# A change to a kernel

A Trainium2 kernel in raw Bass. Each change is traced through the code before it is run; then its result is given, and at the end why.

## The inputs

From the reference program:

~~~python
D_MODEL = 1024
BATCH = 1
SEQ = 256
DEPTH = 2
HEAD_DIM = 64
MLA_HEADS = 8
MLA_Q_RANK = 256
MLA_KV_RANK = 128
MLA_NOPE = 64
MLA_ROPE = 32
MLA_V = 64
DSA_HEADS = 4
IDX_HEADS = 8
IDX_DIM = 32
DSA_TOPK_MAX = 256
DIL_CONFIGS = ((128, 1), (512, 4), (2048, 16))
DIL_HEADS = 4
MIX_WIDTH = (MLA_HEADS + DSA_HEADS + DIL_HEADS) * HEAD_DIM
ROPE_THETA = 500000.0
ROT_HEAD_DIMS = HEAD_DIM // 4
ROT_IDX_DIMS = IDX_DIM // 4
Q_BLOCK = 128
N_GROUPS = 4
EXPERTS_PER_GROUP = 8
TOP_K_IN_GROUP = 2
EXPERT_HIDDEN = 256
DEEPNORM_ALPHA = (2.0 * DEPTH) ** 0.25
DEEPNORM_BETA = (8.0 * DEPTH) ** -0.25
LN_EPS = 1e-5
RMS_EPS = 1e-6
NEG_INF = -1e30
IN_SPLITS = (MLA_Q_RANK, MLA_KV_RANK, MLA_ROPE,
             DSA_HEADS * HEAD_DIM, HEAD_DIM, HEAD_DIM,
             IDX_HEADS * IDX_DIM, IDX_DIM, IDX_HEADS,
             3 * len(DIL_CONFIGS) * DIL_HEADS * HEAD_DIM)
IN_COLS = sum(IN_SPLITS)
GRID_W = 64
CTX_LEN = 256
N_MIXERS = 3
D_FF = 4 * D_MODEL
GLA_HEADS = 4
def setup_inputs(seed=0):
    out = dict(first_inputs(seed))
    for name, value in second_inputs(seed + 1).items():
        if name != "x":
            out[name + "_2"] = value
    return out
def setup_inputs(seed=0):
    import zlib
    import numpy as np
    out = dict(_drawn_inputs(seed))
    spreads = {}
    factors = {'mla_q_norm': 8.0,
     'mla_kv_norm': 8.0,
     'router_group_b': 8.0,
     'router_expert_b': 7.84,
     'gla_b_a2_2': 5.053,
     'gla_norm_2': 23.309,
     'ssd_conv_b_2': 8.0,
     'ssd_d_2': 8.0,
     'ssd_norm_2': 27.277}
    for name, (base, spread) in spreads.items():
        noise = np.random.default_rng([zlib.crc32(name.encode()), seed]).standard_normal(out[name].shape)
        drawn = base * np.exp(spread * noise) if base else spread * noise
        out[name] = __import__('jax').numpy.asarray(drawn.astype(out[name].dtype))
    for name, factor in factors.items():
        out[name] = (out[name] * factor).astype(out[name].dtype)
    return out
~~~

## The kernel

This version passes the check below. Parts that the changes do not touch are left out, as marked.

~~~python
import math
from contextlib import ExitStack
import numpy as np
import concourse.bass as bass
from concourse import mybir
F32 = mybir.dt.float32
F32R = mybir.dt.float32r
I32 = mybir.dt.int32
ALU = mybir.AluOpType
ACT = mybir.ActivationFunctionType
AX = mybir.AxisListType.X
P = 128
D = 1024
KT = D // P
SEQ = 256
# ... lines 16 to 27 left out
CHUNK = 512
N_IN = -(-IN_COLS // CHUNK)
# ... lines 30 to 59 left out
    for half in (HALF_M, HALF_H, HALF_I):
# ... lines 61 to 81 left out
class Ring:
# ... lines 83 to 86 left out
    def plan(self, key, bank):
        self.at[key] = (bank, self.uses[bank])
        self.uses[bank] += 1
    def bank(self, key):
        return self.at[key][0]
    def claim(self, eng, key, l=0, step=0):
        b, i = self.at[key]
        eng.wait_ge(self.empty[b], l * self.uses[b] + (i + 1) + step)
    def filled(self, eng, key, l=0, step=0):
        b, i = self.at[key]
        eng.wait_ge(self.full[b], l * self.uses[b] + (i + 2) + step)
    def read(self, eng, key, l=0, step=0):
        b, i = self.at[key]
        eng.wait_ge(self.empty[b], l * self.uses[b] + (i + 2) + step)
    def fill_done(self, ins, key):
        ins.then_inc(self.full[self.at[key][0]], 1)
    def read_done(self, ins, key):
        ins.then_inc(self.empty[self.at[key][0]], 1)
def plan_block1(full, empty):
    r = Ring(full, empty)
    keys = []
# ... lines 108 to 156 left out
def block1(nc, io, c, XA, dram_ada):
    X = XA[:, 0:TT, :]
    with ExitStack() as ctx:
        place = [ctx]
        def sb(name, shape, dt=F32):
            return place[0].enter_context(nc.sbuf_tensor(name, shape, dt))
        def sem(name):
            return ctx.enter_context(nc.semaphore(name))
        ident, tab = c["ident"], c["tab"]
        bank = c["banks"]
# ... lines 167 to 180 left out
        RC = sb("RC", [P, MC_COLS])
# ... lines 182 to 184 left out
        WD = sb("WD", [P, 2, KT, CHUNK])
# ... lines 186 to 233 left out
        landed = [sem(f"a_{k}_weights_landed") for k in pieces]
# ... lines 235 to 280 left out
        def chunk_src(l, n, half):
# ... lines 282 to 285 left out
            if n == N_IN:
                flat = WD[:, n % 2, :, :].rearrange("p k n -> p (k n)")
# ... lines 288 to 301 left out
        def _(sp):
# ... lines 303 to 307 left out
            with sp.Fori(0, DEPTH, 1) as l:
# ... lines 309 to 317 left out
                def load(q, k, ids, on):
                    sp.wait_ge(used[k], l * QUADS + (TURN_OF[q] + 1))
                    for part in range(1 if k == 2 and q >= MQ else 2):
                        if q < MQ:
                            g0, g1 = (2 * part, 2 * part + 2) if k == 2 else (0, 4)
                            src, dst = piece(k, part, l * NEXP + (4 * q + g0), g0, g1)
                            sp.dma_start(dst, src).then_inc(landed[k], 16)
                        else:
                            for g in range(4):
                                src, dst = piece(k, part, l * NEXP + ids[g], g, g + 1)
                                sp.dma_start(dst, src, cond=on[g]).then_inc(landed[k], 16)
# ... lines 329 to 399 left out
        def _(pe):
            pe.wait_ge(start, 1)
            def turn(l, key, blocks, step=P):
# ... lines 403 to 491 left out
            def ranks(l):
# ... lines 493 to 496 left out
                before, ones = RC[:, MC_LT:MC_LT + P], RC[:, MC_ONE:MC_ONE + P]
# ... lines 498 to 503 left out
            def gather(l, j):
                pe.wait_ge(selg_rdy, l * PAIRS + (GATHERS.index(j) + 1))
# ... lines 506 to 517 left out
            def weights_landed(l, k, i):
                per = 64 if k == 2 else 128
                done = [q for q in TURN_OF if TURN_OF[q] <= TURN_OF[i]]
                pe.wait_ge(landed[k], l * (32 * MQ + per * (QUADS - MQ)) + sum(32 if q < MQ else per for q in done))
# ... lines 522 to 547 left out
            def rows(l):
# ... lines 549 to 591 left out
            with pe.Fori(0, DEPTH, 1) as l:
# ... lines 593 to 609 left out
                flat = WD[:, N_IN % 2, :, :].rearrange("p k n -> p (k n)")
# ... lines 611 to 677 left out
                before = None
                for a, o in STEPS_E:
# ... lines 680 to 686 left out
                    before = a
                    if o is not None:
                        down(l, o)
                        combine(l, a)
                        before = o
# ... lines 692 to 695 left out
        def _(act):
            act.wait_ge(start, 1)
            def copy(l, key, dst, src, func=ACT.Copy):
                r.filled(act, key, l)
                r.read_done(nc.scalar.activation(dst, src, func), key)
# ... lines 701 to 731 left out
            with act.Fori(0, DEPTH, 1) as l:
# ... lines 733 to 801 left out
                def high_rows(l, t):
                    act.wait_ge(x_ready, 2 * TT * l + TT + t + 1)
                    nc.scalar.activation(XH[:, t], X[:, t, :].rearrange("p (n k) -> p k n", k=KT), ACT.Copy).then_inc(xh_done, 1)
# ... lines 805 to 827 left out
                def turned(q):
                    key = ("hT", q)
                    copy(l, key, H[q // MQ][:], bank[r.bank(key)][:, 0:2 * P].rearrange("p (f n) -> p f n", f=2))
# ... lines 831 to 853 left out
        def _(v):
# ... lines 855 to 894 left out
            def soften(l, u):
# ... lines 896 to 898 left out
                m0 = 0 if t == 0 else P
# ... lines 900 to 1000 left out
            with v.Fori(0, DEPTH, 1) as l:
# ... lines 1002 to 1035 left out
                def index_span(t):
                    m0, n = (0, P) if t == 0 else (P, 2 * P)
# ... lines 1038 to 1065 left out
                for u in range(12):
# ... lines 1067 to 1084 left out
                    if u == 9:
# ... lines 1086 to 1089 left out
                        nc.vector.tensor_tensor(DW[:, 0], bc(DW[:, 2, :, 0, :], 2, 3),
                                                MX[:, 4:10, :].rearrange("p (g t) h -> p t g h", g=3), ALU.subtract).then_inc(dilm, 1)
# ... lines 1092 to 1123 left out
                nc.vector.tensor_tensor(RT[:, 1, :, 0:GROUPS], lg, bc(ST[:, 28:30], 2, GROUPS), ALU.subtract).then_inc(rexp_in, 1)
# ... lines 1125 to 1137 left out
                nc.vector.tensor_tensor(ST[:, 18:20], ST[:, 28:30], ST[:, 16:18], ALU.subtract).then_inc(rexp_in, 1)
# ... lines 1139 to 1193 left out
def setup(nc, io, c, X):
    ident, snake, ramp, tab = c["ident"], c["snake"], c["ramp"], c["tab"]
    with ExitStack() as ctx:
        def sb(name, shape, dt=F32):
            return ctx.enter_context(nc.sbuf_tensor(name, shape, dt))
# ... lines 1199 to 1205 left out
        loaded = ctx.enter_context(nc.semaphore("setup_loaded"))
        reduced = ctx.enter_context(nc.semaphore("setup_reduced"))
        cleared = ctx.enter_context(nc.semaphore("setup_cond_cleared"))
# ... lines 1209 to 1254 left out
def constants(nc, ctx):
    def sb(name, shape):
        return ctx.enter_context(nc.sbuf_tensor(name, shape, F32))
# ... lines 1258 to 1261 left out
SLOTS = 2
NEGCLAMP = 43.0
GH, GK, GV, GR = 4, 128, 256, 16
# ... lines 1265 to 1276 left out
        self.src, self.width, self.last = src, width, last
# ... lines 1278 to 1291 left out
def plan_block2(full, empty):
    r = Ring(full, empty)
    keys = []
    def turned(tag):
        return [("uT", tag, k) for k in range(KT)]
    def split(tag, nt):
        return [("uT", tag, s, j) for s in range(nt // 2) for j in range(4)]
    def plan_ffn(i):
        nt = 4 if i == 0 else 2
        sums = 0
        for kind, b, *rest in mlp_steps():
            if kind == "f1":
                r.plan(("f1", i, 4 * b + rest[0]), rest[0] % (2 if nt == 4 else 4))
            elif rest[1] == 1 and (nt == 4 or b == NB - 1):
# ... lines 1306 to 1312 stand in the diff
        return [(what, n, t) for t in ts]
    def head_pre(h):
        return [("kT", h, z) for z in range(2)] + [("A", h, z) for z in range(2)]
    def head_states(h):
# ... lines 1317 to 1326 stand in the diff
    plan_ffn(0)
    r.plan(("cw",), 0)
    for (s, j), b in zip(((s, j) for s in range(2) for j in range(4)), (0, 1, 6, 7, 2, 3, 4, 5)):
        r.plan(("uT", "m1", s, j), b)
    keys = [("dt",), ("dtT",)]
# ... lines 1332 to 1347 left out
    for g in range(SG_):
# ... lines 1349 to 1353 left out
        if g >= 1:
            r.plan(("yT", g - 1), 2)
    r.plan(("yT", SG_ - 1), 2)
    r.plan(("rms",), 4)
    keys = [("sy", n, t) for n in range(2) for t in range(2)] + split("f1", 2)
    for n, k in enumerate(keys):
# ... lines 1360 to 1365 stand in the diff
        return w[r0:r0 + D, c0:c1].rearrange("(k p) n -> p k n", p=P)
    out = {}
    def add(key, src, last):
        out[key] = Stage(src, src.shape[2], last)
    def ffn(i):
        nt = 4 if i == 0 else 2
        for q, (kind, b, *rest) in enumerate(mlp_steps()):
            if q % 4 == 0:
                split = 64 * i + q + 4
# ... lines 1375 to 1381 left out
    for what, c0 in (("gv", 2 * GDK), ("gg", 2 * GDK + GDV)):
# ... lines 1383 to 1407 left out
def block2(nc, io, c, XA, dram_cum, dram_ada):
    with ExitStack() as ctx:
        def sb(name, shape, dt=F32):
            return ctx.enter_context(nc.sbuf_tensor(name, shape, dt))
        def sem(name):
            return ctx.enter_context(nc.semaphore(name))
        ident, snake, bank = c["ident"], c["snake"], c["banks"]
# ... lines 1415 to 1420 stand in the diff
        LNP = sb("LNP", [P, 2, D])
        NEGM = sb("NEGM", [P, 2, P])
# ... lines 1423 to 1432 left out
        ARENA = 26624
        with ExitStack() as mlp:
            def ml(name, shape, dt=F32R):
                return mlp.enter_context(nc.sbuf_tensor(name, shape, dt))
            UH = ml("UH", [P, KT, 2 * SEQ])
            WPH = [ml(f"WPH{q}", [P, 1024]) for q in range(PIECES)]
            UL = ml("UL", [P, KT, 2 * SEQ])
# ... lines 1440 to 1444 left out
        with ExitStack() as conv:
            for name, n in (("ahead_of_XHI", 14336), ("XHI", 4096), ("ahead_of_PHI", 5120), ("PHI", 3072)):
                part = conv.enter_context(nc.sbuf_tensor(name, [P, n], F32R))
# ... lines 1448 to 1453 stand in the diff
            a = cur[0]
            cur[0] += n
            assert cur[0] <= ARENA, cur[0]
            return A_[:, a:a + n]
        QD = carve(2048).rearrange("p (h n) -> p h n", h=GH)
        KD = carve(2048).rearrange("p (h n) -> p h n", h=GH)
# ... lines 1460 to 1467 left out
        S = carve(512).rearrange("p (z n) -> p z n", z=2)
# ... lines 1469 to 1472 left out
        AT = A_[0:2 * GR, 20480:20992]
        WA2 = A_[0:2 * GR, 20992:22016].rearrange("p (z n) -> p z n", z=2)
        LSG = V.rearrange("p t n -> p (t n)").rearrange("p (h n) -> p h n", h=GH)
        def entering(h, s):
# ... lines 1477 to 1483 stand in the diff
        XTOK = carve(8192).rearrange("p (t n) -> p t n", t=4)
        BTOK = carve(2048).rearrange("p (t g n) -> p t g n", t=2, g=SG_)
# ... lines 1486 to 1491 left out
        DTL = A_[0:2 * SH, 21760:22272]
        XW = MB[:, :, 1, :].rearrange("p b (t n) -> p b t n", t=2)
        o = 18432
        PRE = A_[:, o:o + 1040].rearrange("p (b s n) -> p b s n", b=2, s=2)
        ACC = A_[:, o + 1040:o + 2064].rearrange("p (b s n) -> p b s n", b=2, s=2)
        XD = A_[:, o + 2064:o + 3088].rearrange("p (b n) -> p b n", b=2)
# ... lines 1498 to 1503 stand in the diff
        WST = sb("WST", [P, 2, 64])
        EC = sb("EC", [P, 2, 64])
# ... lines 1506 to 1512 left out
        number = {k: n for n, k in enumerate(order)}
        landed = [sem(f"b_weights_landed{s}") for s in range(SLOTS)]
# ... lines 1515 to 1518 left out
        ul_done = sem("b_x_low_part")
        conv_hi, conv_lo = sem("b_conv_weights_high"), sem("b_conv_weights_low")
        x_low = sem("b_mixer_x_low")
# ... lines 1522 to 1524 left out
        w2_in = sem("b_gla_small")
# ... lines 1526 to 1540 left out
        x_rdy = sem("b_x_ready")
# ... lines 1542 to 1554 left out
        ec_in, ec_out = sem("b_cum_ready"), sem("b_cum_exp")
        xw_rdy = sem("b_state_inputs")
        seg_rdy, seg_exp = sem("b_segments"), sem("b_segments_exp")
# ... lines 1558 to 1563 stand in the diff
        def piece_src(i, q):
            kind, b, *rest = STEPS_F[q]
            slot = number[(kind, i, b)] % SLOTS
            if kind == "f1":
                return W[:, slot, :, rest[0] * P:(rest[0] + 1) * P]
            return rows_view(slot)[:, 2 * rest[1]:2 * rest[1] + 2, rest[0] * CHUNK:(rest[0] + 1) * CHUNK]
# ... lines 1570 to 1572 left out
        def piece_used(eng, i, q):
# ... lines 1574 to 1579 left out
            else:
                eng.wait_ge(sum_used, silent.index((i, q)) + 1)
# ... lines 1582 to 1585 left out
        def _(sp):
# ... lines 1587 to 1589 left out
            for n, key in enumerate(order):
                if n >= SLOTS:
                    old = order[n - SLOTS]
                    if chunks[old].last is None:
                        sp.wait_ge(part_done, partial.index(old) + 1)
# ... lines 1595 to 1598 left out
                for half in range(2):
# ... lines 1600 to 1605 left out
                    sp.dma_start(dst, src).then_inc(landed[n % SLOTS], 16)
        @block.gpsimd
        def _(pool):
# ... lines 1609 to 1613 left out
            def ln_load(i, j):
                n = 2 * i + j
                if n:
                    pool.wait_ge(gained, n)
                pool.dma_start(LNP[:, 0, :], io["ln_g_2"][i, j, :].partition_broadcast(P)).then_inc(ln_in, 16)
                pool.dma_start(LNP[:, 1, :], io["ln_b_2"][i, j, :].partition_broadcast(P)).then_inc(ln_in, 16)
            def gains_load(i):
                if i:
                    pool.wait_ge(x_rdy, X_LN[1])
# ... lines 1623 to 1638 stand in the diff
                pool.dma_start(CVR[k:k + 1, :], io["ssd_conv_w_2"][0, k:k + 1, :]).then_inc(conv_in, 16)
            pool.dma_start(CVR[5:6, :], io["ssd_conv_b_2"][0:1, :]).then_inc(conv_in, 16)
            pool.dma_start(DROW[:, 0, :], io["ssd_dt_bias_2"].rearrange("a z h -> a (z h)")[0, :].partition_broadcast(P)).then_inc(ssd_in, 16)
# ... lines 1642 to 1660 left out
        def _(pe):
            pe.wait_ge(start, 1)
            def weights(key):
                n = number[key]
                pe.wait_ge(landed[n % SLOTS], 32 * (n // SLOTS + 1))
                return W[:, n % SLOTS]
            def mm(key, cols, lhs, rhs, start=True, stop=True, rows=P):
                return nc.tensor.matmul(bank[r.bank(key)][0:rows, cols[0]:cols[1]], lhs, rhs, start=start, stop=stop)
            def turn(key, j, src):
# ... lines 1670 to 1672 left out
            def turned(tag, src, nt, snaked, ready=None):
                for k in range(KT):
                    key = ("uT", tag, k)
                    r.claim(pe, key)
                    if ready is not None:
                        ready(k)
                    for t in range(nt):
                        if snaked and t < 2:
                            last = mm(key, (t * P, (t + 1) * P), src(t, k), snake[:])
                        else:
                            last = turn(key, t, src(t, k))
                    r.fill_done(last, key)
            def x_tile(t, k):
# ... lines 1686 to 1692 stand in the diff
                        for k in (2 * j, 2 * j + 1):
                            for t in (2 * s, 2 * s + 1):
                                c = 2 * (k % 2) + t % 2
                                if snaked and t < 2:
                                    last = mm(key, (c * P, (c + 1) * P), x_tile(t, k), snake[:])
                                else:
                                    last = turn(key, c, x_tile(t, k))
                        r.fill_done(last, key)
            def out_tile(t, k):
                return OT[:, k // 2, t, (k % 2) * P:(k % 2 + 1) * P]
            def await_turned(tag):
                for k in range(KT):
                    r.read(pe, ("uT", tag, k))
            def across(key, w, m, n0, n1, rows=P):
                r.claim(pe, key)
                for k in range(KT):
                    last = mm(key, (0, n1 - n0), w[:, k, m[0]:m[1]], UT[:, k, n0:n1], k == 0, k == KT - 1, rows=m[1] - m[0])
                r.fill_done(last, key)
            def along(key, w, t, width):
                r.claim(pe, key)
                for k in range(KT):
                    last = mm(key, (0, width), UT[:, k, t * P:(t + 1) * P], w[:, k, 0:width], k == 0, k == KT - 1)
                r.fill_done(last, key)
            def ffn(i, nt, before):
                turned_x(f"f{i}", nt, False, before)
                for q, (kind, b, *rest) in enumerate(STEPS_F):
                    pe.wait_ge(lo_done, 64 * i + q + 1)
                    wh, wl = piece_view(WPH, q), piece_view(WPL, q)
                    if kind == "f1":
                        key = ("f1", i, 4 * b + rest[0])
                        r.claim(pe, key)
                        for k in range(KT):
                            if q == 0 and k % 2 == 0:
                                pe.wait_ge(ul_done, 8 * i + (4 if nt == 4 else 0) + k // 2 + 1)
# ... lines 1727 to 1730 left out
                    n, kp = rest
# ... lines 1732 to 1735 left out
                    for t in range(nt):
# ... lines 1737 to 1740 left out
                        for k in range(2):
                            tok = slice(t * P, (t + 1) * P)
                            hh, hl = HH[b % 2][:, 2 * kp + k, tok], HL[b % 2][:, 2 * kp + k, tok]
                            for z, (a, x) in enumerate(((hh, wh), (hh, wl), (hl, wh))):
                                last = nc.tensor.matmul(bank[r.bank(key)][:, :], a, x[:, k, :], start=first and k == 0 and z == 0,
                                                        stop=last_block and kp == 1 and k == 1 and z == 2, skip_group_check=True)
                        if last_block and kp == 1:
# ... lines 1748 to 1760 stand in the diff
            for h in range(GH):
                for z in range(2):
                    key = ("gl", h, z)
# ... lines 1764 to 1776 stand in the diff
                    key = ("kT", h, z)
                    r.claim(pe, key)
                    for ch in range(4):
                        last = turn(key, ch, HAT[:, h % 2, z, 1, ch * P:(ch + 1) * P])
                    r.fill_done(last, key)
                for z in range(2):
                    key = ("A", h, z)
                    r.claim(pe, key)
                    for ch in range(4):
                        sl = slice(ch * P, (ch + 1) * P)
                        last = mm(key, (ch * P, (ch + 1) * P), HAT[:, h % 2, z, 1, sl], HAT[:, h % 2, z, 0, sl])
                    r.fill_done(last, key)
            STEPS = ((2, 3), (3, 2), (0, 1))
            def head_states(h):
                vcol = slice(h * GV, (h + 1) * GV)
                for z in range(2):
                    r.read(pe, ("kT", h, z))
                for n in range(3):
                    key = ("kvs", h, n)
                    r.claim(pe, key)
                    for z in range(2):
                        ch = STEPS[n][z]
                        last = mm(key, (z * GV, (z + 1) * GV), KTOK[:, h % 2, z, ch, :], V[:, ch, vcol])
                    r.fill_done(last, key)
            enter = {(3, 0): 0, (0, 0): 1, (1, 0): 2, (2, 1): 0, (1, 1): 1, (0, 1): 2}
            def head_out(h):
                vcol = slice(h * GV, (h + 1) * GV)
                pe.wait_ge(am_rdy, h + 1)
                pe.wait_ge(st_rdy, h + 1)
                for s in range(2):
                    key = ("go", h, s)
                    r.claim(pe, key)
                    for j in range(2):
                        ch = 2 * s + j
                        cols = (j * GV, (j + 1) * GV)
                        terms = [(AM[:, h % 2, ch * P:(ch + 1) * P], V[:, ch, vcol])]
                        for z in range(2):
                            if (ch, z) in enter:
                                terms.append((HAT[:, h % 2, z, 0, ch * P:(ch + 1) * P], entering(h, enter[(ch, z)])[:, z, :]))
                        for q, (a, b) in enumerate(terms):
                            last = mm(key, cols, a, b, q == 0, q == len(terms) - 1)
                    r.fill_done(last, key)
            part("gv", 0, range(4))
# ... lines 1820 to 1851 stand in the diff
            r.claim(pe, key)
            for m in range(NX + 2 * SG_):
                last = nc.tensor.transpose(bank[r.bank(key)][:, 6 * m:6 * m + 6], CVR[:, m * P:(m + 1) * P], ident[0:6, 0:6])
            r.fill_done(last, key)
            turned_x("m1", 4, True, X_LN[0])
# ... lines 1857 to 1860 left out
            for k in range(KT):
                if k % 2 == 0:
                    pe.wait_ge(x_low, 4 + k // 2 + 1)
# ... lines 1864 to 1894 left out
            for m in range(NX + 2 * SG_ + 1):
                if m == CUM_AT:
                    sums()
                if m < NX + 2 * SG_:
                    key = ("sc", m)
                    pe.wait_ge(conv_lo, m + 1)
                    hi = PHI[:, m % 3]
                    lo = WLO[:, number[("sc", m // 4)] % SLOTS, :, (m % 4) * P:(m % 4 + 1) * P]
# ... lines 1903 to 1960 left out
            def out_part(n, c2):
                w = weights(("sy", n, c2))
                for t in range(2):
# ... lines 1964 to 1966 left out
                    for k in range(KT):
                        kk = c2 * KT + k
# ... lines 1969 to 1999 left out
        def _(act):
            act.wait_ge(start, 1)
            def copy(key, dst, src, func=ACT.Copy, **kw):
                r.filled(act, key)
                r.read_done(nc.scalar.activation(dst, src, func, **kw), key)
            def turned(tag, nt, lay, kind):
                for k in range(KT):
                    key = ("uT", tag, k)
                    b = bank[r.bank(key)]
                    r.filled(act, key)
                    if kind is None:
                        last = nc.scalar.activation(UT[:, k, 0:nt * P], b[:, 0:nt * P], ACT.Copy)
                    else:
                        for s in range(nt // 2):
                            last = nc.scalar.activation(UT[:, k, s * SEQ:(s + 1) * SEQ], b[:, s * SEQ:(s + 1) * SEQ], ACT.Identity,
                                                        bias=acols[:, lay, kind, k, s:s + 1], scale=acols[:, lay, kind + 1, k, s:s + 1])
                    r.read_done(last, key)
            def split(tag, s, lay, kind, high):
                for j in range(4):
                    key = ("uT", tag, s, j)
                    r.filled(act, key)
                    for k in (2 * j, 2 * j + 1):
                        last = nc.scalar.activation(high[:, k, s * SEQ:(s + 1) * SEQ], bank[r.bank(key)][:, (k % 2) * SEQ:(k % 2 + 1) * SEQ],
                                                    ACT.Identity, bias=acols[:, lay, kind, k, s:s + 1], scale=acols[:, lay, kind + 1, k, s:s + 1])
                    last.then_inc(high_done, 1)
            def high_parts(i, q0, q1):
                for q, (kind, b, *rest) in tuple(enumerate(STEPS_F))[q0:q1]:
                    if q % 4 == 0:
                        n = number[(kind, i, b)]
                        act.wait_ge(landed[n % SLOTS], 32 * (n // SLOTS + 1))
                    if q >= PIECES:
                        piece_used(act, i, q - PIECES)
                    nc.scalar.activation(piece_view(WPH, q), piece_src(i, q), ACT.Copy).then_inc(hi_done, 1)
            def std(n, a, b):
# ... lines 2034 to 2040 stand in the diff
                nc.scalar.activation(LSG[:, h, :], LSG[:, h, :], ACT.Exp)
            act.drain()
            for h in range(GH):
# ... lines 2044 to 2051 left out
            def key_turns(h):
                for z in range(2):
# ... lines 2054 to 2056 left out
                    copy(key, KTOK[:, h % 2, z], bank[r.bank(key)][:, :].rearrange("p (c n) -> p c n", c=4))
            def part(what, n, ts):
                dst, func = (V, ACT.Copy) if what == "gv" else (G, ACT.Silu)
                for t in ts:
# ... lines 2061 to 2088 stand in the diff
                for t in (2 * s, 2 * s + 1):
                    std(SQ_LN[0] + t, t, t + 1)
                split("f0", s, 0, 2, UH)
            high_parts(0, PIECES, len(STEPS_F))
            copy(("cw",), CW, bank[r.bank(("cw",))][:, 0:192].rearrange("p (m k) -> p m k", k=6))
# ... lines 2094 to 2097 left out
            act.wait_ge(landed[n % SLOTS], 32 * (n // SLOTS + 1))
            nc.scalar.activation(PHI[:, 2, :, 0:2 * SH], W[:, n % SLOTS, :, 0:2 * SH], ACT.Copy).then_inc(dt_hi, 1)
            split("m1", 1, 1, 0, XHI)
            def conv_high(m):
                n = number[("sc", m // 4)]
                if m % 4 == 0:
                    act.wait_ge(landed[n % SLOTS], 32 * (n // SLOTS + 1))
                if m >= 2:
                    r.filled(act, ("sc", m - 3) if m >= 3 else ("dt",))
                nc.scalar.activation(PHI[:, m % 3], W[:, n % SLOTS, :, (m % 4) * P:(m % 4 + 1) * P], ACT.Copy).then_inc(conv_hi, 1)
# ... lines 2108 to 2126 left out
            for m in range(NX + 2 * SG_ + 1):
# ... lines 2128 to 2135 left out
                if m >= 1:
# ... lines 2137 to 2144 left out
                    elif q < NX + SG_:
                        nc.scalar.activation(BDL[:, q - NX, :], acc[:, 0, :], ACT.Silu, bias=bias)
                        nc.scalar.activation(XD[:, q % 2, SEQ:2 * SEQ], acc[:, 1, :], ACT.Silu, bias=bias).then_inc(xd_rdy, 1)
# ... lines 2148 to 2219 left out
        def _(v):
# ... lines 2221 to 2230 left out
            def normalize(nsq, t0, t1):
# ... lines 2232 to 2235 left out
                for t in range(t0, t1):
                    nc.vector.tensor_scalar(XA[:, t, :], XA[:, t, :], MV[:, t, 0:1], ST[:, 32 + t:33 + t],
                                            ALU.subtract, ALU.mult).then_inc(x_rdy, 1)
# ... lines 2239 to 2243 left out
            def lows(tag, s, lay, kind, high, low, done, first):
                sl = slice(s * SEQ, (s + 1) * SEQ)
                for j in range(4):
                    key = ("uT", tag, s, j)
                    v.wait_ge(high_done, first + 4 * s + j + 1)
                    for k in (2 * j, 2 * j + 1):
                        nc.vector.tensor_scalar(UT[:, k, sl], bank[r.bank(key)][:, (k % 2) * SEQ:(k % 2 + 1) * SEQ],
                                                acols[:, lay, kind + 1, k, s:s + 1], acols[:, lay, kind, k, s:s + 1], ALU.mult, ALU.add)
                    v.drain().then_inc(r.empty[r.bank(key)], 1)
                    nc.vector.tensor_tensor(low[:, 2 * j:2 * j + 2, sl], UT[:, 2 * j:2 * j + 2, sl], high[:, 2 * j:2 * j + 2, sl].bitcast(F32),
                                            ALU.subtract).then_inc(done, 1)
            def residual(name, args, nt, a, nsq, scale=None, between=None):
                v.wait_ge(mb_in, 64 if name == "gy" else 96)
# ... lines 2257 to 2284 left out
            def low_part(i, q):
                v.wait_ge(hi_done, 64 * i + q + 1)
                nc.vector.tensor_tensor(piece_view(WPL, q), piece_src(i, q), piece_view(WPH, q).bitcast(F32),
                                        ALU.subtract).then_inc(lo_done, 1)
            def ffn(i, nt):
# ... lines 2290 to 2319 left out
                for q, (kind, b, *rest) in enumerate(STEPS_F):
# ... lines 2321 to 2326 left out
                    if kind == "f1":
                        hidden(b, rest[0])
                    elif rest[1] == 1:
# ... lines 2330 to 2335 stand in the diff
                for z in range(2):
                    key = ("gl", h, z)
                    r.filled(v, key)
                    r.read_done(nc.vector.tensor_scalar(LG[:, h, z, :], bank[r.bank(key)][:, :], GB2[:, z * GH + h:z * GH + h + 1],
# ... lines 2340 to 2390 left out
            def attn_mask(h):
                am = AM[:, h % 2].rearrange("p (c n) -> p c n", c=4)
                tmp = LG[:, h, 0, :].rearrange("p (c n) -> p c n", c=4)
                for z, dst in ((0, am), (1, tmp)):
                    key = ("A", h, z)
                    r.filled(v, key)
                    r.read_done(nc.vector.tensor_tensor(dst, bank[r.bank(key)][:, :].rearrange("p (c n) -> p c n", c=4),
                                                        bc(TRI[:, z, :], 1, 4), ALU.mult), key)
                v.drain()
                nc.vector.tensor_tensor(am, am, tmp, ALU.add).then_inc(am_rdy, 1)
# ... lines 2401 to 2467 left out
            head_cums(3)
            squares(1)
# ... lines 2470 to 2477 stand in the diff
            normed(0)
            head_taken(2)
            gains(1)
            head_taken(3)
            squares(2)
# ... lines 2483 to 2488 stand in the diff
                nc.vector.tensor_tensor(FOLD[:], scale, bc(GCOL[:, n, 1, :], 2, 2), ALU.mult)
                v.drain()
# ... lines 2491 to 2494 left out
            def gy_between(n, t):
                if n == 0 and t == 3:
# ... lines 2497 to 2511 stand in the diff
            def conv_low(m):
                w = (slice(None), number[("sc", m // 4)] % SLOTS, slice(None), slice((m % 4) * P, (m % 4 + 1) * P))
                v.wait_ge(conv_hi, m + 1)
                nc.vector.tensor_tensor(WLO[w], W[w], PHI[:, m % 3].bitcast(F32), ALU.subtract).then_inc(conv_lo, 1)
# ... lines 2516 to 2632 left out
            nc.vector.tensor_tensor(UT[:, :, 0:SEQ], XLO[:, :, 0:SEQ].bitcast(F32), XHI[:, :, 0:SEQ].bitcast(F32), ALU.add).then_inc(x_whole, 1)
# ... lines 2634 to 2651 left out
            v.drain()
            def sy_between(n, t):
                if n == 1 and t == 0:
# ... lines 2655 to 2661 stand in the diff
_FIRST = ["x", "positions", "w_in", "mla_q_norm", "mla_kv_norm", "mla_w_uq", "mla_w_ukv", "w_o", "ln1_g", "ln1_b",
          "router_group_w", "router_group_b", "router_expert_w", "router_expert_b", "expert_w_gate",
# ... lines 2664 to 2668 left out
def hybrid_kernel(nc, io, out):
    with ExitStack() as ctx:
# ... lines 2671 to 2680 left out
        stored = ctx.enter_context(nc.semaphore("stored"))
# ... lines 2682 to 2701 left out
~~~

## The check

Each version is built for the chip and then run in the instruction-level simulator with its race detector on. The run must end, and the outputs must be finite and agree with the reference within bounds. A version can fail by a data race, a semaphore race, a deadlock, NaN or inf, wrong values, a read of memory that it has not written, or a refusal by the build. The simulator fills memory that was never written with NaN and refuses most reads of bytes that still belong to an earlier tile.

## Change 1, to the kernel above

~~~diff
--- before.py
+++ after.py
@@ -1306,7 +1306,7 @@
                 for t in range(nt):
                     r.plan(("f2", i, b, rest[0], t), 2 + sums % 6 if nt == 4 else 4 + sums)
                     sums += 1
-    keys += turned("m0")
+    keys += split("m0", 4)
     keys += [("ga",)] + [("gl", h, z) for h in range(GH) for z in range(2)]
     keys += [("gq", h) for h in range(GH)] + [("gk", h) for h in range(GH)]
     def along(what, n, ts):
@@ -1317,10 +1317,18 @@
         return [("kvs", h, n) for n in range(3)]
     def head_out(h):
         return [("go", h, s) for s in range(2)]
-    keys += along("gv", 0, range(4)) + head_pre(0) + along("gv", 1, range(4)) + head_states(0) + head_pre(1)
-    keys += along("gg", 0, range(2)) + head_out(0) + head_states(1) + along("gg", 0, range(2, 4)) + head_out(1)
-    keys += along("gg", 1, range(2)) + head_pre(2) + head_pre(3) + head_states(2) + head_states(3)
-    keys += along("gg", 1, range(2, 4)) + head_out(2) + head_out(3)
+    for n, k in enumerate(keys):
+        r.plan(k, n % 8)
+    beside = [head_pre(0), head_states(0) + head_pre(1), head_out(0) + head_states(1) + head_out(1),
+              head_pre(2) + head_pre(3) + head_states(2) + head_states(3) + head_out(2) + head_out(3)]
+    turn = 0
+    for (what, half), heads in zip((("gv", 0), ("gv", 1), ("gg", 0), ("gg", 1)), beside):
+        for n, k in enumerate(along(what, half, range(4))):
+            r.plan(k, 1 + n)
+        for k in heads:
+            r.plan(k, (5, 6, 7, 0)[turn % 4])
+            turn += 1
+    keys = []
     keys += turned("o0") + [("gy", n, t) for n in range(2) for t in range(4)] + split("f0", 4)
     for n, k in enumerate(keys):
         r.plan(k, n % 8)
@@ -1360,6 +1368,9 @@
         r.plan(k, n % 8)
     plan_ffn(1)
     return r
+def gla_pieces():
+    out = [("ga", 0, 0)] + [(what, 0, h) for what in ("gq", "gk") for h in range(GH)]
+    return out + [(what, n, kp) for what in ("gv", "gg", "gy") for n in range(2) for kp in range(4)]
 def plan_chunks(io):
     def cols(name, c0, c1, r0=0, lead=0):
         w = io[name][lead]
@@ -1415,6 +1426,8 @@
         with ExitStack() as low:
             XLO = low.enter_context(nc.sbuf_tensor("XLO", [P, KT, 2 * SEQ], F32R))
             WLO = low.enter_context(nc.sbuf_tensor("WLO", [P, SLOTS, KT, CHUNK], F32R))
+            XHG = low.enter_context(nc.sbuf_tensor("XHG", [P, KT, 2 * SEQ], F32R))
+            WHL = low.enter_context(nc.sbuf_tensor("WHL", [P, 2, 1024], F32R))
         UT = sb("UT", [P, KT, 2 * SEQ])
         W = sb("W", [P, SLOTS, KT, CHUNK])
         MB = sb("MB", [P, 2, 2, D])
@@ -1448,6 +1461,10 @@
                 if name == "XHI":
                     XHI = part[:].rearrange("p (k n) -> p k n", k=KT)
             PHI = part[:].rearrange("p (b k n) -> p b k n", b=3, k=KT)
+        with ExitStack() as gla:
+            for name, n in (("ahead_of_XHO", 16384), ("XHO", 4096)):
+                part = gla.enter_context(nc.sbuf_tensor(name, [P, n], F32R))
+            XHO = part[:].rearrange("p (k n) -> p k n", k=KT)
         A_ = sb("ARENA", [P, ARENA])
         cur = [0]
         def carve(n):
@@ -1477,7 +1494,7 @@
             if h % 2 == 0:
                 return SRS[:, s]
             return (QD[:, 0], QD[:, 1], KD[:, 0])[s].rearrange("p (z n) -> p z n", z=2)
-        TMPR = A_[:, 18432:19456].rearrange("p (b n) -> p b n", b=2)
+        TMPR = A_[:, 20480:21504].rearrange("p (b n) -> p b n", b=2)
         cur[0] = 0
         BDL = carve(2048).rearrange("p (g n) -> p g n", g=SG_)
         CDL = carve(2048).rearrange("p (g n) -> p g n", g=SG_)
@@ -1498,6 +1515,8 @@
         CW = A_[:, o + 3088:o + 3280].rearrange("p (m k) -> p m k", k=6)
         SUMS = A_[:, o + 4096:o + 5120].rearrange("p (z j n) -> p z j n", z=2, j=2)
         CVR = A_[0:6, 8192:12288]
+        with ExitStack() as tail:
+            WHT = tail.enter_context(nc.sbuf_tensor("WHT", [P, 2, 1024], F32R))
         DT = sb("DT", [P, 4, 64])
         DA = sb("DA", [P, 4, 64])
         CUM = sb("CUM", [P, 5, 64])
@@ -1558,6 +1577,45 @@
         w_rdy = sem("b_segment_weights")
         y_rdy = sem("b_ssd_out")
         rms_rdy = sem("b_ssd_squares")
+        g_hi, g_lo = sem("b_gla_pieces_high"), sem("b_gla_pieces_low")
+        g_part = sem("b_gla_partial_piece_used")
+        g_xlow = sem("b_gla_x_low_part")
+        go_hi = sem("b_gla_out_high_part")
+        GP = gla_pieces()
+        YP = GP.index(("gy", 0, 0))
+        g_silent = [p for p in GP if p[0] in ("gv", "gg", "gy") and p[2] < 3 and p[:2] != ("gy", 1)]
+        def gp_chunk(p):
+            what, n, sub = GP[p]
+            return number[(what, n) if what in ("gv", "gg", "gy") else what]
+        def gp_cut(p):
+            what, n, sub = GP[p]
+            if what == "ga":
+                return slice(None), slice(0, 2 * GR)
+            if what in ("gq", "gk"):
+                return slice(None), slice(sub * P, (sub + 1) * P)
+            return slice(2 * sub, 2 * sub + 2), slice(None)
+        def gp_high(p):
+            what = GP[p][0]
+            flat = WHL[:, p % 4] if p % 4 < 2 else WHT[:, p % 4 - 2]
+            if what == "ga":
+                return flat[:, 0:KT * 2 * GR].rearrange("p (k n) -> p k n", k=KT)
+            return flat.rearrange("p (k n) -> p k n", k=KT if what in ("gq", "gk") else 2)
+        def gp_low(p):
+            rows, cols = gp_cut(p)
+            return WLO[:, gp_chunk(p) % SLOTS, rows, cols]
+        def gp_raw(p):
+            rows, cols = gp_cut(p)
+            return W[:, gp_chunk(p) % SLOTS, rows, cols]
+        def gp_used(eng, p):
+            what, n, sub = GP[p]
+            if what == "ga":
+                r.filled(eng, ("ga",))
+            elif what in ("gq", "gk"):
+                r.filled(eng, (what, sub))
+            elif sub == 3:
+                r.filled(eng, (what, n, 3))
+            else:
+                eng.wait_ge(g_part, g_silent.index(GP[p]) + 1)
         STEPS_F = mlp_steps()
         def rows_view(slot):
             return W[:, slot].rearrange("p k n -> p (k n)").rearrange("p (k n) -> p k n", k=4)
@@ -1623,16 +1681,27 @@
                 for a in range(2):
                     for s in range(2 if i == 0 else 1):
                         pool.dma_start(MB[:, a, s, :], dram_ada[i, s, (2 + 3 * a) * D:(3 + 3 * a) * D].partition_broadcast(P)).then_inc(mb_in, 16)
-            ln_load(0, 0)
-            gains_load(0)
+            def low_piece(p):
+                pool.wait_ge(g_hi, p + 1)
+                nc.gpsimd.tensor_tensor(gp_low(p), gp_raw(p), gp_high(p).bitcast(F32), ALU.subtract).then_inc(g_lo, 1)
             pool.wait_ge(w2_zero, 1)
             for z in range(2):
                 pool.dma_start(WA2[z * GR:(z + 1) * GR, z, :], io["gla_w_a2_2"][0, z]).then_inc(gn_in, 16)
+            for p in range(4):
+                low_piece(p)
             pool.dma_start(GGAIN, io["gla_norm_2"][0, :].partition_broadcast(P)).then_inc(gain_in, 16)
             for n in range(3):
                 for q, name in enumerate(("ln_g_2", "ln_b_2")):
                     pool.dma_start(GCOL[:, n, q, :], io[name][n // 2, n % 2].rearrange("(k p) -> p k", p=P),
                                    allow_slow_non_contiguous=True).then_inc(gcol_in, 16)
+            for p in range(4, YP):
+                low_piece(p)
+            r.filled(pool, ("gg", 1, 3))
+            gains_load(0)
+            for p in range(YP, len(GP)):
+                low_piece(p)
+            r.filled(pool, ("gy", 1, 3))
+            ln_load(0, 0)
             ln_load(0, 1)
             r.filled(pool, ("f1", 0, 4 * NB - 1))
             for k in range(SCONV):
@@ -1686,7 +1755,8 @@
                 return XA[:, t, k * P:(k + 1) * P]
             def turned_x(tag, nt, snaked, before):
                 for s in range(nt // 2):
-                    pe.wait_ge(x_rdy, before + 2 * s + 2)
+                    if before is not None:
+                        pe.wait_ge(x_rdy, before + 2 * s + 2)
                     for j in range(4):
                         key = ("uT", tag, s, j)
                         r.claim(pe, key)
@@ -1748,13 +1818,15 @@
                             r.fill_done(last, key)
                     if not (last_block and kp == 1):
                         last.then_inc(sum_used, 1)
-            turned("m0", x_tile, 4, True)
-            await_turned("m0")
-            w = weights("ga")
+            turned_x("m0", 4, True, None)
             key = ("ga",)
+            pe.wait_ge(g_lo, 1)
             r.claim(pe, key)
             for k in range(KT):
-                last = mm(key, (0, 512), w[:, k, 0:2 * GR], UT[:, k, :], k == 0, k == KT - 1, rows=2 * GR)
+                if k % 2 == 0:
+                    pe.wait_ge(g_xlow, 4 + k // 2 + 1)
+                for z, (a, x) in enumerate(((gp_high(0), XHG), (gp_high(0), XLO), (gp_low(0), XHG))):
+                    last = mm(key, (0, 512), a[:, k, :], x[:, k, :], k == 0 and z == 0, k == KT - 1 and z == 2, rows=2 * GR)
             r.fill_done(last, key)
             pe.wait_ge(gn_in, 32)
             r.read(pe, ("ga",))
@@ -1764,13 +1836,35 @@
                     r.claim(pe, key)
                     r.fill_done(mm(key, (0, 512), WA2[:, z, h * P:(h + 1) * P], AT), key)
             for what in ("gq", "gk"):
-                w = weights(what)
                 for h in range(GH):
-                    across((what, h), w, (h * P, (h + 1) * P), 0, 512)
-            def part(what, n, ts):
-                w = weights((what, n))
-                for t in ts:
-                    along((what, n, t), w, t, CHUNK)
+                    p = GP.index((what, 0, h))
+                    hi, lo = gp_high(p), gp_low(p)
+                    pe.wait_ge(g_lo, p + 1)
+                    key = (what, h)
+                    r.claim(pe, key)
+                    for k in range(KT):
+                        for z, (a, x) in enumerate(((hi, XHG), (hi, XLO), (lo, XHG))):
+                            last = mm(key, (0, 512), a[:, k, :], x[:, k, :], k == 0 and z == 0, k == KT - 1 and z == 2)
+                    r.fill_done(last, key)
+            def part(what, n, kps, ts=range(4)):
+                for kp in kps:
+                    p = GP.index((what, n, kp))
+                    hi, lo = gp_high(p), gp_low(p)
+                    xh = XHO if what == "gy" else XHG
+                    pe.wait_ge(g_lo, p + 1)
+                    for t in ts:
+                        key = (what, n, t)
+                        if kp == 0:
+                            r.claim(pe, key)
+                        for k in range(2):
+                            kk, tok = 2 * kp + k, slice(t * P, (t + 1) * P)
+                            for z, (x, a) in enumerate(((xh, hi), (xh, lo), (XLO, hi))):
+                                last = nc.tensor.matmul(bank[r.bank(key)][:, :], x[:, kk, tok], a[:, k, :], start=kp == 0 and k == 0 and z == 0,
+                                                        stop=kp == 3 and k == 1 and z == 2, skip_group_check=True)
+                        if kp == 3:
+                            r.fill_done(last, key)
+                    if GP[p] in g_silent:
+                        last.then_inc(g_part, 1)
             def head_pre(h):
                 pe.wait_ge(hats, h + 1)
                 for z in range(2):
@@ -1820,32 +1914,36 @@
             for t in range(4):
                 r.read(pe, ("gl", t, 1))
             head_pre(0)
-            part("gv", 1, range(4))
+            part("gv", 1, (0, 1))
             for t in range(4):
                 r.read(pe, ("gv", 0, t))
             head_states(0)
+            part("gv", 1, (2, 3))
             head_pre(1)
-            part("gg", 0, range(2))
+            part("gg", 0, (0, 1))
             head_out(0)
             head_states(1)
-            part("gg", 0, range(2, 4))
+            part("gg", 0, (2, 3))
             head_out(1)
-            part("gg", 1, range(2))
+            part("gg", 1, (0, 1))
             head_pre(2)
+            part("gg", 1, (2,))
             head_pre(3)
+            part("gg", 1, (3,))
             for t in range(4):
                 r.read(pe, ("gv", 1, t))
             head_states(2)
             head_states(3)
-            part("gg", 1, range(2, 4))
             head_out(2)
             head_out(3)
             turned("o0", out_tile, 4, True, lambda k: pe.wait_ge(o_rdy, 1 if k < KT // 2 else 2))
             await_turned("o0")
-            for n in range(2):
-                w = weights(("gy", n))
-                for t in range(4):
-                    along(("gy", n, t), w, t, CHUNK)
+            part("gy", 0, range(4))
+            part("gy", 1, (0, 1, 2), (0, 1))
+            part("gy", 1, (3,), (0,))
+            part("gy", 1, (3,), (1,))
+            for t in (2, 3):
+                part("gy", 1, range(4), (t,))
             ffn(0, 4, 0)
             pe.wait_ge(conv_in, 96)
             key = ("cw",)
@@ -2034,7 +2132,17 @@
                 act.wait_ge(sq_in, n)
                 nc.scalar.activation(ST[:, 16 + a:16 + b], ST[:, a:b], ACT.Sqrt).then_inc(sq_out, 1)
             act.wait_ge(cols_rdy, 1)
-            turned("m0", 4, 0, 0)
+            def high_piece(p):
+                if p == 0 or gp_chunk(p) != gp_chunk(p - 1):
+                    n = gp_chunk(p)
+                    act.wait_ge(landed[n % SLOTS], 32 * (n // SLOTS + 1))
+                if p >= 4:
+                    gp_used(act, p - 4)
+                nc.scalar.activation(gp_high(p), gp_raw(p), ACT.Copy).then_inc(g_hi, 1)
+            for s in range(2):
+                split("m0", s, 0, 0, XHG)
+            for p in range(4):
+                high_piece(p)
             copy(("ga",), AT, bank[r.bank(("ga",))][0:2 * GR, :])
             for h in range(GH):
                 act.wait_ge(lsg_in, h + 1)
@@ -2061,28 +2169,44 @@
                     key = (what, n, t)
                     copy(key, dst[:, t, n * CHUNK:(n + 1) * CHUNK], bank[r.bank(key)][:, :], func)
             for h in range(GH):
+                high_piece(4 + h)
                 copy(("gq", h), QD[:, h, :], bank[r.bank(("gq", h))][:, :], scale=GK ** -0.5)
+            for h in range(GH):
+                high_piece(8 + h)
+                copy(("gk", h), KD[:, h, :], bank[r.bank(("gk", h))][:, :])
             decays(0)
-            for h in range(2):
-                copy(("gk", h), KD[:, h, :], bank[r.bank(("gk", h))][:, :])
+            high_piece(12)
             decays(1)
-            for h in range(2, GH):
-                copy(("gk", h), KD[:, h, :], bank[r.bank(("gk", h))][:, :])
+            for p in (13, 14, 15):
+                high_piece(p)
             act.wait_ge(lsg_used, 1)
             part("gv", 0, range(4))
+            high_piece(16)
             key_turns(0)
+            for p in (17, 18, 19):
+                high_piece(p)
             part("gv", 1, range(4))
+            high_piece(20)
             key_turns(1)
+            for p in (21, 22, 23):
+                high_piece(p)
             part("gg", 0, range(4))
+            high_piece(24)
             decays(2)
-            part("gg", 1, range(2))
             decays(3)
             key_turns(2)
             key_turns(3)
             std(1, 0, 8)
-            part("gg", 1, range(2, 4))
+            part("gg", 1, range(4))
+            for p in range(YP, YP + 4):
+                high_piece(p)
             std(2, 8, 16)
-            turned("o0", 4, 0, None)
+            for k in range(KT):
+                key = ("uT", "o0", k)
+                r.filled(act, key)
+                nc.scalar.activation(XHO[:, k, :], bank[r.bank(key)][:, :], ACT.Copy).then_inc(go_hi, 1)
+            for p in range(YP + 4, len(GP)):
+                high_piece(p)
             high_parts(0, 0, PIECES)
             act.wait_ge(folded, 1)
             for s in range(2):
@@ -2330,6 +2454,9 @@
                         sums(b, rest[0])
             nc.vector.memset(WA2, 0.0).then_inc(w2_zero, 1)
             nc.vector.tensor_scalar(acols[:, :, 1::2], acols[:, :, 1::2], 1.0, None, ALU.add).then_inc(cols_rdy, 1)
+            v.drain()
+            for s in range(2):
+                lows("m0", s, 0, 0, XHG, XLO, g_xlow, 0)
             v.wait_ge(w2_in, 48)
             v.wait_ge(rows_in, 16)
             def gate_logits(h):
@@ -2470,8 +2597,8 @@
             variance(0)
             head_hats(3)
             attn_mask(2)
+            attn_mask(3)
             states(2)
-            attn_mask(3)
             states(3)
             v.wait_ge(gain_in, 16)
             gains(0)
@@ -2483,6 +2610,10 @@
             squares(3)
             variance(1)
             normed(1)
+            for k in range(KT):
+                key = ("uT", "o0", k)
+                v.wait_ge(go_hi, k + 1)
+                r.read_done(nc.vector.tensor_tensor(XLO[:, k, :], bank[r.bank(key)][:, :], XHO[:, k, :].bitcast(F32), ALU.subtract), key)
             v.wait_ge(gcol_in, 96)
             for lay, kind, n in ((0, 2, 0), (1, 0, 1), (1, 2, 2)):
                 shift, scale = acols[:, lay, kind], acols[:, lay, kind + 1]
@@ -2497,15 +2628,15 @@
                     for q in range(2):
                         low_part(0, q)
                 if n == 1 and t % 2 == 1:
-                    lows("f0", t // 2, 0, 2, UH, UL, ul_done, 0)
+                    lows("f0", t // 2, 0, 2, UH, UL, ul_done, 8)
             residual("gy", (), 4, 0, SQ_LN[0], None, gy_between)
             ffn(0, 4)
-            lows("m1", 0, 1, 0, XHI, XLO, x_low, 8)
+            lows("m1", 0, 1, 0, XHI, XLO, x_low, 16)
             n = number[("dt",)] % SLOTS
             v.wait_ge(dt_hi, 1)
             nc.vector.tensor_tensor(WLO[:, n, :, 0:2 * SH], W[:, n, :, 0:2 * SH], PHI[:, 2, :, 0:2 * SH].bitcast(F32),
                                     ALU.subtract).then_inc(dt_lo, 1)
-            lows("m1", 1, 1, 0, XHI, XLO, x_low, 8)
+            lows("m1", 1, 1, 0, XHI, XLO, x_low, 16)
             for b in range(2):
                 nc.vector.memset(PRE[:, b], 0.0)
             v.drain().then_inc(pads, 1)
@@ -2655,7 +2786,7 @@
                     for q in range(2):
                         low_part(1, q)
                 if n == 1 and t == 1:
-                    lows("f1", 0, 1, 2, UH, UL, ul_done, 16)
+                    lows("f1", 0, 1, 2, UH, UL, ul_done, 24)
             residual("sy", (), 2, 0, SQ_LN[2], lambda t: ST[:, 36 + t:37 + t], sy_between)
             ffn(1, 2)
             last_norm(4, SQ_LN[3], 2)
~~~

### Trace

1. Hunks in order.
- plan_block2: `split("m0", 4)` keys; the GLA keys get bank lists: gv/gg on 1..4, heads on 5, 6, 7, 0.
- `gla_pieces`: 33 pieces.
- XHG (4096 words) and WHL (2048) go after XLO and WLO in the closed `low` stack.
- XHO sits at arena words 16384..20480; TMPR moves to 20480..21504; WHT (2048 words) lies over DT, DA and what follows.
- Semaphores g_hi, g_lo, g_part, g_xlow, go_hi, with helper functions.
- Pool: `low_piece`, and later `gains_load(0)` and `ln_load(0, 0)`.
- PE: `turned_x` with None, three-term products, `part` by row pairs.
- ACT: `high_piece`, the XHO copy. DVE: lows for m0, attn_mask(3) before states(2), XLO for o0, starts 8, 16, 24.

2. Aliases. The stack closes before `UT = sb(...)`, `W`, `MB`, so XLO (4096) lies on UT (4096), WLO (8192) on W (8192), XHG on MB (2*2*1024 = 4096) and WHL on LNP (2048). `lows` therefore subtracts in place, and so does `low_piece`, element on element. Each Q7 core stays on its own partitions of W and gp_high, and the operands are in SBUF, so Pool may run it.

3. Does a DMA into MB hit XHG while PE reads it? The last XHG reader is part gg 1, kp 3, t 3. `r.filled(pool, ("gg", 1, 3))` stands before `gains_load(0)`, and the increment sits on that matmul. PE matmuls complete in program order, as the Trainium skill's TensorE page states, so all earlier XHG reads are over. LNP is loaded after `r.filled(pool, ("gy", 1, 3))`. With ts split, (gy,1,3) is filled by the very last gy matmul, which covers WHL too.

4. m0 input. ACT split increments high_done 8 times, and DVE lows wait 1..8 with first 0. Later uses start at 8 (f0, 8 increments), 16 (m1, 8) and 24 (f1, 4), which match the edits. `v.drain()` stands between the acols add and its first read. PE waits g_xlow 5..8 in ga; 8 means both halves are whole, which also covers the XHG writes that lows awaited. The removed `await_turned("m0")` is replaced by this.

5. turned_x layout: for k=3, t=1, c = 2*1+1 = 3, columns 384..512; ACT reads `(k % 2) * SEQ` = 256..512. It matches. With None the x_rdy wait vanishes; the old m0 turns had no such wait after `start`.

6. Piece numbers: ga 0, gq 1..4, gk 5..8, gv 9..16, gg 17..24, gy 25..32. Could `g_silent.index` fail for gy 1? gp_used is called with at most 32-4 = 28, which is (gy,0,3), so no. Silent order: p 9,10,11 give g_part 1,2,3; 13..15 give 4..6; 17..19 give 7..9; 21..23 give 10..12; 25..27 give 13..15. PE issues the pieces in that order, so the counts hold.

7. Overwriting a high piece: slot p%4 is rewritten after PE used p-4, and PE itself waited `g_lo, p+1`, so Pool's read is over as well. For gy 1, pieces 29..32 fill slots 1,2,3,0 and stay, so the four token passes find them intact.

8. Shapes: ga high is [P,8,32] against W[:, slot, :, 0:32], output 32 rows by 512. gq is [P,8,128]. gv is [P,2,512] with lhs XHG[:, kk, tok]. Operands are all F32R. kp runs 0..3, start only at kp 0, k 0, z 0, with each (what,n,t) in its own bank; open groups do not share one.

9. ACT order, first trips. high 0..3, copy ga, then high 4 needs ga filled: PE has g_lo 1. high 5 needs gq 0 filled (g_lo 2). high 8 needs gq 3 filled, which needs piece 4: done. high 12 needs gk 3, which needs piece 8: done. high 13..15 need g_part 1..3. Copying gv 0 needs piece 12: done. Pool's GGAIN load follows pieces 0..3 and depends on nothing from gains.

10. Middle trip. high 16 needs (gv,0,3) filled. high 17, 18 need g_part 4, 5; high 19 needs gv 1 kp 2, which is behind head_states(0): kvs on 5, 6, 7, earlier kT0 (ACT copied) and A0 z0 (DVE). high 20 needs (gv,1,3). key_turns(1): kT1 on 0 and 5, A1 on 6, 7; bank 5 needs kvs(0,0) read.

11. high 23 needs g_part 9, behind head_out(0) and head_states(1). go0 takes 0, 5; kvs1 takes 6, 7, 0; so kvs(1,2) waits until go(0,0) is read. Does DVE read go(0,0) before it waits in states(1)? Those DVE calls are in left-out lines. The order pre1, out0, states1 on PE would suit it, but nothing printed settles it.

12. Last heads: kT2 7,0; A2 5,6; kT3 7,0; A3 5,6; kvs2 7,0,5; kvs3 6,7,0; go2 5,6; go3 7,0. kvs(2,2) on 5 needs A3 z0 read. Old DVE order, states(2) then attn_mask(3), would stop there; the swapped lines avoid it. AM[1] is rewritten after A3 filled, which follows head_out(1) on PE. go2 on 6 needs kvs(3,0), read by states(3).

13. ACT now copies gg 1 after `std(1, 0, 8)`. Heads no longer need banks 1..4, so no bank stalls. std(1) follows key_turns(3) as formerly. high 25..28 need g_part 10..12 and (gg,1,3), all issued before out2.

14. o0: PE fills k, ACT writes XHO, go_hi k+1, DVE writes XLO[k] and frees the bank; await_turned waits for all. XLO overwrite of the m0 low part comes after gg on PE. Is XHO clear of OT, G and V at 16384..20480? The carve lines are left out. ACT writes k 0..3 there while normed(1) may still run; not decidable here.

15. gy banks 0..3 and 4..7. high 29..31 need g_part 13..15, 32 needs (gy,0,3). PE's gy 1 depends on no DVE read of gy, so the late ln_load cannot close a cycle. lows f0 s 0 writes UT 0:256 after PE turned f0, which is behind all gy matmuls.

16. WHT covers DT, DA, CUM, WST, EC (256+256+320+128+128 = 1088 words) and 960 more words, whose names, if any, are left out. The five named serve the SSD part, later. TMPR on AT and WA2: gl matmuls finish long before the gy residual. For sy it meets ACC and XD, whose convolution use is earlier; other TMPR users are not shown.

17. Slot reuse: SP waits for chunk last keys; with kp outermost, (what,n,3) is filled last in each chunk, so the release still means the whole chunk. Those last keys are in left-out lines.

18. Weighing: no printed fault. The riskiest new access is the XHG/MB overlay, closed by `r.filled(pool, ("gg", 1, 3))`. What remains is the unseen DVE order around go(0,0) against states(1), a possible deadlock, and the arena and WHT overlays. A pass is expected.

Verdict before the run: it passes the check (chance of passing: 70 in 100).

### Result

The version passed the check. It also gave the right result on a Trainium2 chip.

## Why change 1 passed

A near version failed with a data race:

~~~text
RaceCondition: Single-core race (core 0)
WRITE(XHG) without proper synchronization with prior op WRITE(ARENA) that updates b_gla_small to 16, but this WRITE only waited on b_gla_small >= 0. The prior op is SDMA packets on SWDGE queue 0 (qPoolDynamic) engines 0,1,2,3,4,5,6,7,8,9,10,11,12,13,14,15 (#60 on engine 0).
Prior Instruction I-6308 :  PL DMACopy out=[dt.float32@ARENA_set+24064:[[26624, 128], [1, 256]]] in=[dt.float32@in_tri_set:[[256, 128], [1, 256]]] queue=qPoolDynamic mode=Copy oob_is_err=True cce_op=AluOpType.bypass single_packet=False ant_dge_precooked=False  update:S[b_gla_small]+=16
[cut]
~~~

From that version to this one (the hunks that bear on the fault; 7 others are left out):

~~~diff
--- before.py
+++ after.py
@@ -1427,5 +1427,6 @@
             XLO = low.enter_context(nc.sbuf_tensor("XLO", [P, KT, 2 * SEQ], F32R))
             WLO = low.enter_context(nc.sbuf_tensor("WLO", [P, SLOTS, KT, CHUNK], F32R))
-            WHG = low.enter_context(nc.sbuf_tensor("WHG", [P, 4, 1024], F32R))
+            XHG = low.enter_context(nc.sbuf_tensor("XHG", [P, KT, 2 * SEQ], F32R))
+            WHL = low.enter_context(nc.sbuf_tensor("WHL", [P, 2, 1024], F32R))
         UT = sb("UT", [P, KT, 2 * SEQ])
         W = sb("W", [P, SLOTS, KT, CHUNK])
@@ -1462,9 +1463,7 @@
             PHI = part[:].rearrange("p (b k n) -> p b k n", b=3, k=KT)
         with ExitStack() as gla:
-            for name, n in (("ahead_of_WHY", 16384), ("WHY", 4096), ("ahead_of_XHG", 1536), ("XHG", 4096)):
+            for name, n in (("ahead_of_XHO", 16384), ("XHO", 4096)):
                 part = gla.enter_context(nc.sbuf_tensor(name, [P, n], F32R))
-                if name == "WHY":
-                    WHY = part[:].rearrange("p (s n) -> p s n", s=4)
-            XHG = part[:].rearrange("p (k n) -> p k n", k=KT)
+            XHO = part[:].rearrange("p (k n) -> p k n", k=KT)
         A_ = sb("ARENA", [P, ARENA])
         cur = [0]
@@ -1694,8 +1695,5 @@
                     pool.dma_start(GCOL[:, n, q, :], io[name][n // 2, n % 2].rearrange("(k p) -> p k", p=P),
                                    allow_slow_non_contiguous=True).then_inc(gcol_in, 16)
-            for p in range(4, 9):
-                low_piece(p)
-            ln_load(0, 0)
-            for p in range(9, YP):
+            for p in range(4, YP):
                 low_piece(p)
             r.filled(pool, ("gg", 1, 3))
@@ -1703,4 +1701,6 @@
             for p in range(YP, len(GP)):
                 low_piece(p)
+            r.filled(pool, ("gy", 1, 3))
+            ln_load(0, 0)
             ln_load(0, 1)
             r.filled(pool, ("f1", 0, 4 * NB - 1))
~~~

Change 1 lays new operands over memory that DMAs also fill, so the weak place is the first write of an overlay against a load already in flight. In the near version `XHG` began at arena word 16384 + 4096 + 1536 = 22016 and ended at 26112. The message shows Pool's copy of `in_tri_set` into `ARENA_set+24064`, 256 words, inside that range. The write of `XHG` "only waited on b_gla_small >= 0". It is likely ACT's `split("m0", s, 0, 0, XHG)`, which has no wait on `w2_in`; the message does not name the writer's engine.

Here `XHG` follows `XLO` (4096) and `WLO` (8192) in the closed stack, exactly on `MB` (4096), clear of that table. `MB` takes DMAs too, but `gains_load(0)` now stands behind `r.filled(pool, ("gg", 1, 3))`. That fill follows every GLA projection read of `XHG`, because matmuls complete in program order. `XHO` covers 16384 to 20480, also clear of 24064. `WHL` lies on `LNP`, whose first load waits for `r.filled(pool, ("gy", 1, 3))`.

The rule comes from the message: a write that overlaps an earlier DMA's write must be ordered after that DMA's completion. The Trainium skill's DMA page supports it, as only the full completion count shows that data has landed.

The trace in hindsight. The forecast was right. Step 3 decided it: the DMAs into `MB` and `LNP`, which share bytes with `XHG` and `WHL`, are held behind the last matmul that reads these. The premise "with kp outermost" in step 17 does not hold for `gy` 1: `for t in (2, 3): part("gy", 1, range(4), (t,))` takes those token tiles one at a time. `("gy", 1, 3)` is still filled last, so the conclusion stands. The recount gives the same 33 pieces, 15 `g_part` increments, head banks and `high_done` starts 8, 16, 24. Steps 11, 14, 16 and 17 rested partly on left-out lines: the DVE order around `go(0,0)`, the arena under `XHO`, the names under the rest of `WHT`, and the chunk release keys. The simulator pass settles these for the checker; the chip run shows a right result once, not an ordering proof. The trace did not ask which start-time loads meet the first write of `XHG`, where the near version failed; the late `gains_load(0)` quoted in step 3 closes it for `MB`.

To carry over. When a tensor is overlaid on memory that DMAs fill, compute its word range and check its first write against each load already in flight there, as well as its last read against the next load.
